# A change to a kernel

A Trainium2 kernel in raw Bass. Each change is traced through the code before it is run; then its result is given, and at the end why.

## The inputs

From the reference program:

~~~python
D_MODEL = 1024
BATCH = 1
SEQ = 512
DEPTH = 2
HEAD_DIM = 64
D_FF = 2816
D_PLE = 256
ATTN_Q_HEADS = 8
ATTN_KV_HEADS = 2
ATTN_GROUP = ATTN_Q_HEADS // ATTN_KV_HEADS
WINDOW = 128
ROPE_THETA = 500000.0
ROPE_DIM = HEAD_DIM // 4
MLSTM_HEADS = 4
MLSTM_CHUNK = 64
MLSTM_CONV = 4
GATE_CAP = 15.0
RWKV_HEADS = 4
RWKV_W_RANK = 64
RWKV_A_RANK = 64
RWKV_G_RANK = 128
RWKV_GN_EPS = 64e-5
NORM_EPS = 1e-6
NEG_INF = -1e30
ATTN_W = ATTN_Q_HEADS * HEAD_DIM
KV_W = ATTN_KV_HEADS * HEAD_DIM
MLSTM_W = MLSTM_HEADS * HEAD_DIM
RWKV_W = RWKV_HEADS * HEAD_DIM
D_MIX = ATTN_W + MLSTM_W + RWKV_W
ATTN_COLS = ATTN_W + 2 * KV_W
MLSTM_COLS = 4 * MLSTM_W + 2 * MLSTM_HEADS
RWKV_COLS = 3 * RWKV_W + RWKV_W_RANK + RWKV_A_RANK + RWKV_G_RANK
D_IN = ATTN_COLS + MLSTM_COLS + RWKV_COLS
DEPTH_2 = 1
N_HEADS_A = 8
N_KV_A = 2
GQA_GROUP = N_HEADS_A // N_KV_A
N_HEADS_B = 8
WIDTH_A = N_HEADS_A * HEAD_DIM
WIDTH_B = N_HEADS_B * HEAD_DIM
KV_WIDTH_A = N_KV_A * HEAD_DIM
CONV_WIDTH = 3
def setup_inputs(seed=0):
    out = dict(first_inputs(seed))
    for name, value in second_inputs(seed + 1).items():
        if name != "x":
            out[name + "_2"] = value
    return out
def setup_inputs(seed=0):
    import zlib
    import numpy as np
    out = dict(_drawn_inputs(seed))
    spreads = {}
    factors = {'attn_sinks': 6.024,
     'mlstm_i_bias': 8.0,
     'rwkv_k_k': 7.556,
     'rwkv_ln_b': 5.182,
     'ln_ffn2_post': 2.792,
     'ln_ple_pre': 3.942,
     'qa_norm_g_2': 8.0,
     'ka_norm_g_2': 8.0,
     'qb_norm_g_2': 6.523,
     'kb_norm_g_2': 8.0,
     'outa_norm_g_2': 4.639,
     'outb_norm_g_2': 4.156,
     'norm2_g_2': 3.239,
     'conv_b_2': 8.0}
    for name, (base, spread) in spreads.items():
        noise = np.random.default_rng([zlib.crc32(name.encode()), seed]).standard_normal(out[name].shape)
        drawn = base * np.exp(spread * noise) if base else spread * noise
        out[name] = __import__('jax').numpy.asarray(drawn.astype(out[name].dtype))
    for name, factor in factors.items():
        out[name] = (out[name] * factor).astype(out[name].dtype)
    return out
~~~

## The kernel

This version passes the check below. Parts that the changes do not touch are left out, as marked.

~~~python
from contextlib import ExitStack
import numpy as np
import concourse.bass as bass
from concourse import mybir
F32 = mybir.dt.float32
I32 = mybir.dt.int32
F32R = mybir.dt.float32r
ACT = mybir.ActivationFunctionType
ALU = mybir.AluOpType
AX = mybir.AxisListType.X
P = 128
S = 512
# ... lines 13 to 19 left out
SLOTS = 4
# ... lines 21 to 33 left out
                  ("ffn2_post", 8), ("ple_pre", 8), ("ple_post", 8), ("conv", 16), ("m_norm", 2), ("mu", 8),
                  ("w0", 2), ("a0", 2), ("k_k", 2), ("k_a", 2), ("r_k", 2), ("ln_w", 2), ("ln_b", 2),
                  ("sinks", 8), ("i_bias", 1), ("f_bias", 1)):
    VEC[_name] = _at
    _at += _n
NVEC = _at
VEC2 = {}
_at = 0
for _name, _n in (("norm1", 8), ("qa", 1), ("ka", 1), ("qb", 1), ("kb", 1), ("outa", 4), ("outb", 4), ("norm2", 8),
                  ("conv", 2 * 4 * KF)):
    VEC2[_name] = _at
    _at += _n
NVEC2 = _at
MATS = ("ident", "ones", "halves", "rope_turn", "swap", "axial_turn", "strict_low", "strict_up", "incl_up", "causal")
class Stage:
    def __init__(self, nc, c, name):
        self.nc, self.c, self.name = nc, c, name
        self.ctx, self.sem_ctx, self.sems = ExitStack(), ExitStack(), []
    def __enter__(self):
        self.ctx.__enter__()
        return self
    def sb(self, name, shape, dt=F32):
        return self.ctx.enter_context(self.nc.sbuf_tensor(f"{self.name}_{name}", shape, dt))
    def sem(self, name):
        s = self.sem_ctx.enter_context(self.nc.semaphore(f"{self.name}_{name}"))
        self.sems.append(s)
        return s
    def zero_stale(self):
        for stage in self.c.stale:
            for s in stage.sems:
                self.nc.gpsimd.sem_clear(s)
    def __exit__(self, *e):
        if e[0] is None:
            self.nc.all_engine_barrier()
            for stage in self.c.stale:
                stage.sem_ctx.close()
            self.c.stale = [self]
        return self.ctx.__exit__(*e)
def settle(nc, c):
    for stage in c.stale:
        for s in stage.sems:
            nc.gpsimd.sem_clear(s)
        stage.sem_ctx.close()
    c.stale = []
    nc.all_engine_barrier()
class Chain:
    def __init__(self, eng, sem):
        self.eng, self.sem, self.n = eng, sem, 0
    def mark(self, ins):
        self.n += 1
        ins.then_inc(self.sem, 1)
    def wait(self):
        if self.n:
            self.eng.wait_ge(self.sem, self.n)
    def link(self, ins):
        self.mark(ins)
        self.wait()
class Chip:
    stale = []
# ... lines 93 to 105 stand in the diff
class Unit:
    def __init__(self, n, slot, after, src):
        self.n, self.slot, self.after, self.src = n, slot, after, src
class Weights:
    def __init__(self, c, raw, sem):
        self.c, self.raw, self.units, self.held = c, raw, [], {}
        self.raw_ready = [sem(f"w_raw_ready{s}") for s in range(SLOTS)]
        self.hi_ready, self.lo_ready, self.done = sem("w_hi_ready"), sem("w_lo_ready"), sem("mm_done")
        self.loaded = self.split = self.rested = 0
    def add(self, src, slot):
        n = len(self.units)
        self.units.append(Unit(n, slot, self.held.get(slot), src))
        self.held[slot] = n
        return n
    def hi(self, n):
        return self.c.space[:, self.units[n].slot, 0, :]
    def lo(self, n):
        return self.c.space[:, self.units[n].slot, 1, :]
    def load_to(self, sp, end):
        while self.loaded < end:
            n = self.loaded
            if n >= SLOTS:
                sp.wait_ge(self.lo_ready, n - SLOTS + 1)
            sp.dma_start(self.raw[:, n % SLOTS, :], self.units[n].src).then_inc(self.raw_ready[n % SLOTS], 16)
            self.loaded += 1
    def hi_to(self, act, nc, end):
        while self.split < end:
            n = self.split
            act.wait_ge(self.raw_ready[n % SLOTS], 16 * (n // SLOTS + 1))
            if self.units[n].after is not None:
                act.wait_ge(self.done, self.units[n].after + 1)
            nc.scalar.copy(self.hi(n), self.raw[:, n % SLOTS, :]).then_inc(self.hi_ready, 1)
            self.split += 1
    def lo_to(self, dve, nc, end):
        while self.rested < end:
            n = self.rested
            dve.wait_ge(self.hi_ready, n + 1)
            nc.vector.tensor_tensor(self.lo(n), self.raw[:, n % SLOTS, :], self.hi(n).bitcast(F32),
                                    ALU.subtract).then_inc(self.lo_ready, 1)
            self.rested += 1
def products_up(nc, c, bank, n, a, b):
    W = c.W
    t = slice(a * P, b * P)
    for k in range(KD):
        cols = slice(k * P, (k + 1) * P)
        for i, (part, moving) in enumerate(((W.hi(n), c.h_hi), (W.hi(n), c.h_lo), (W.lo(n), c.h_hi))):
            m = nc.tensor.matmul(c.ps[:, bank, t], part[:, cols], moving[:, k, t], start=(k == 0 and i == 0),
                                 stop=(k == KD - 1 and i == 2))
    return m
def products_down(nc, c, bank, n, x_hi, x_lo, first, final, halves=(0, 1)):
    W = c.W
    for i, (x, part) in enumerate(((x_hi, W.hi(n)), (x_hi, W.lo(n)), (x_lo, W.hi(n)))):
        for half in halves:
            m = nc.tensor.matmul(c.ps[:, bank + half, :], x, part[:, half * S:(half + 1) * S], start=(first and i == 0),
                                 stop=(final and i == 2))
    return m
def pair(c, bank):
    return c.ps[:, bank:bank + 2, :].rearrange("p b n -> p (b n)")
# ... lines 164 to 233 left out
class Up:
    def __init__(self, c, turn, srcs, slots, order, segments, before=None):
        self.c, self.turn, self.order, self.segments, self.before = c, turn, order, segments, before
        self.u0, self.tiles = len(c.W.units), len(srcs)
        for n, src in enumerate(srcs):
            c.W.add(src, slots[n] if n < EARLY else RING[n % 2])
# ... lines 240 to 243 left out
    def tensor_first(self, pe, nc, turns):
        c = self.c
        for s, (a, b) in enumerate(self.segments):
            for i in range(SLOTS):
                if i == 0:
                    pe.wait_ge(c.h_ready, NT * self.turn.t + b)
                if s == 0:
                    pe.wait_ge(c.W.lo_ready, self.u0 + i + 1)
                    if self.before is not None:
                        self.before(pe, i)
                m = products_up(nc, c, self.bank(i), self.u0 + i, a, b)
# ... lines 255 to 258 left out
    def tensor_tile(self, pe, nc, n):
        c = self.c
        pe.wait_ge(c.W.lo_ready, self.u0 + n + 1)
        if self.before_in_bank(n) is not None:
            self.wait_evacuated(pe, self.before_in_bank(n))
        products_up(nc, c, self.bank(n), self.u0 + n, 0, NT).then_inc(c.W.done, 1)
class Down:
# ... lines 266 to 285 left out
    def tensor_tail(self, pe, nc, operand, turn):
        c = self.c
        first = self.rows - TAIL
# ... lines 289 to 322 left out
class Start:
    def __init__(self, c, a, turn):
        self.c, self.a, self.turn = c, a, turn
    def load(self, sp):
# ... lines 327 to 333 left out
        c.W.load_to(sp, SLOTS)
# ... lines 335 to 349 left out
    def scalar(self, act, nc):
        act.wait_ge(self.c.made, 4)
        for n in range(NT):
# ... lines 353 to 355 left out
            self.c.W.hi_to(act, nc, n + 1)
        self.turn.scalar_hi(act, nc, NT - 1)
        self.c.W.hi_to(act, nc, EARLY)
    def vector(self, dve, nc):
        for n in range(NT):
# ... lines 361 to 363 left out
            self.c.W.lo_to(dve, nc, n + 1)
        self.turn.vector_lo(dve, nc, NT - 1)
        self.c.W.lo_to(dve, nc, EARLY)
# ... lines 367 to 384 left out
        ch.link(nc.vector.tensor_scalar(c.turns, c.ang, 1.0 / TWO_PI, MAGIC, ALU.mult, ALU.add))
        ch.link(nc.vector.tensor_scalar(c.turns, c.turns, MAGIC, None, ALU.subtract))
        for part in (C1, C2, C3):
            ch.link(nc.vector.scalar_tensor_tensor(out=c.ang, in0=c.turns, scalar=-part, in1=c.ang, op0=ALU.mult,
                                                   op1=ALU.add))
        nc.vector.tensor_scalar(c.ang, c.ang, EDGE, -EDGE, ALU.min, ALU.max).then_inc(c.reduced, 1)
class Activations:
    def __init__(self, c):
        self.c = c
        self.free = [c.W.held.get(k // 2) for k in range(KF)]
    def hi(self, k):
        return self.c.space[:, k // 2, 0, (k % 2) * S:(k % 2 + 1) * S]
    def lo(self, k):
        return self.c.space[:, k // 2, 1, (k % 2) * S:(k % 2 + 1) * S]
    def wait_free(self, eng, k):
        if self.free[k] is not None:
            eng.wait_ge(self.c.W.done, self.free[k] + 1)
    def release(self, d0):
        for k in range(KF):
            self.c.W.held[k // 2] = d0 + k
def down_slots():
    return tuple(RING[k % 2] for k in range(KF - TAIL)) + tuple(range(TAIL))
class Ffn(Up):
    def __init__(self, c, turn, w_in, w_out, slots, order=IN_ORDER, segments=PAIRS, before=None):
        super().__init__(c, turn, [w_in[n] for n in range(UP)], slots, order, segments, before)
        self.f0 = c.f_count
        c.f_count += KF
        self.a = Activations(c)
        d0 = len(c.W.units)
        self.a.release(d0)
        self.down = Down(c, [w_out[k] for k in range(KF)], down_slots())
    def wait_evacuated(self, pe, m):
        if m % 2 == 0:
            pe.wait_ge(self.c.silu_ready, self.f0 + m // 2 + 1)
        else:
            pe.wait_ge(self.c.product, self.f0 + m // 2 + 1)
    def operand(self, k, n):
        t = slice(n * P, (n + 1) * P)
        return self.a.hi(k)[:, t], self.a.lo(k)[:, t]
    def free_banks(self, pe, n):
        for m in range(UP - 8, UP):
            if self.bank(m) // 2 == n:
                self.wait_evacuated(pe, m)
    def tensor_rest(self, pe, nc):
        for n in range(SLOTS, UP):
            self.tensor_tile(pe, nc, n)
    def tensor_down(self, pe, nc):
        c = self.c
        ends = [max(m for m in range(UP - 8, UP) if self.bank(m) // 2 == n) for n in range(NT)]
        for k in range(KF - TAIL):
            pe.wait_ge(c.act_ready, self.f0 + k + 1)
            if k == 0:
                self.down.tensor_row(pe, nc, k, self.operand, sorted(range(NT), key=lambda n: ends[n]), self.free_banks)
            else:
                self.down.tensor_row(pe, nc, k, self.operand, range(NT))
        pe.wait_ge(c.act_ready, self.f0 + KF)
    def scalar(self, act, nc):
        c, W = self.c, self.c.W
        W.hi_to(act, nc, self.u0 + EARLY)
        for n in range(UP):
            q = n // 2
            if n >= SLOTS:
                W.hi_to(act, nc, self.u0 + n + 3)
            if n % 2 == 0:
                act.wait_ge(W.done, self.u0 + n + 1)
                if self.f0 + q >= 2:
                    act.wait_ge(c.product, self.f0 + q - 1)
                nc.scalar.activation(c.s[:, q % 2, :], c.ps[:, self.bank(n), :], ACT.Silu).then_inc(c.silu_ready, 1)
            else:
                act.wait_ge(c.product, self.f0 + q + 1)
                self.a.wait_free(act, q)
                nc.scalar.copy(self.a.hi(q), c.p[:, q % 2, :]).then_inc(c.act_hi, 1)
    def vector(self, dve, nc):
        c, W = self.c, self.c.W
        W.lo_to(dve, nc, self.u0 + EARLY)
        for n in range(UP):
            q = n // 2
            if n >= SLOTS:
                W.lo_to(dve, nc, self.u0 + n + 3)
            if n % 2:
                dve.wait_ge(W.done, self.u0 + n + 1)
                dve.wait_ge(c.silu_ready, self.f0 + q + 1)
                nc.vector.tensor_tensor(c.p[:, q % 2, :], c.s[:, q % 2, :], c.ps[:, self.bank(n), :],
                                        ALU.mult).then_inc(c.product, 1)
                dve.wait_ge(c.act_hi, self.f0 + q + 1)
                nc.vector.tensor_tensor(self.a.lo(q), c.p[:, q % 2, :], self.a.hi(q).bitcast(F32),
                                        ALU.subtract).then_inc(c.act_ready, 1)
    def end(self):
        return self.down.d0 + KF
class Proj(Up):
    def __init__(self, c, turn, w_in, tiles, gates, slots, order=IN_ORDER, segments=PAIRS, before=None):
        total = tiles + (1 if gates else 0)
        super().__init__(c, turn, [w_in[n] for n in range(total)], slots, order, segments, before)
        self.plain, self.gates = tiles, gates
        self.s0 = c.stored_count
        c.stored_count += tiles
    def wait_evacuated(self, pe, m):
        pe.wait_ge(self.c.stored, self.s0 + m + 1)
    def end(self):
        return self.u0 + self.tiles
    def tensor_rest(self, pe, nc):
        for n in range(SLOTS, self.tiles):
            self.tensor_tile(pe, nc, n)
    def scalar(self, act, nc):
        c, W = self.c, self.c.W
        W.hi_to(act, nc, self.u0 + EARLY)
        for n in range(self.plain):
            if n >= SLOTS:
                W.hi_to(act, nc, min(self.u0 + n + 3, self.end()))
            act.wait_ge(W.done, self.u0 + n + 1)
            nc.scalar.copy(c.proj[:, n, :], c.ps[:, self.bank(n), :]).then_inc(c.stored, 1)
    def vector(self, dve, nc):
        self.c.W.lo_to(dve, nc, self.end())
class MixProj(Proj):
    def __init__(self, c, turn, w_in, slots):
        super().__init__(c, turn, w_in, MIX_TILES - 1, True, slots)
    def bank(self, n):
        return n if n < SLOTS else n % 2
    def before_in_bank(self, n):
        return n - 2 if n >= SLOTS + 2 else n - 4
    def wait_tile(self, eng, n):
        if R_T <= n < R_T + KD:
            eng.wait_ge(self.mixed, n - R_T + 1)
        elif MQ_T <= n < GATE_T:
            eng.wait_ge(self.convolved, n - MQ_T + 1)
        else:
            eng.wait_ge(self.c.stored, self.s0 + n + 1)
    def wait_evacuated(self, pe, m):
        self.wait_tile(pe, m)
    def place(self, st, l):
        self.vec = self.c.vecs[:, l, :]
        self.own = st.sb("own_share", [P, KD])
        self.own_set, self.mixed = st.sem("own_set"), st.sem("mixed")
        self.tapped, self.convolved = st.sem("tapped"), st.sem("convolved")
    def tap(self, back, n):
        at = VEC["conv"] + 4 * (3 - back) + n - MQ_T
        return self.vec[:, at:at + 1]
    def tensor_with(self, pe, nc, attention, factors):
        for n in range(SLOTS, self.tiles):
            self.tensor_tile(pe, nc, n)
            factors.tensor_before(pe, n)
            attention.tensor_after(pe, nc, n)
            factors.tensor_after(pe, nc, n)
        attention.tensor_end(pe, nc)
    def first_part(self, act, nc, n):
        c, bank = self.c, self.c.ps[:, self.bank(n), :]
        if n == GATE_T:
            return
        if R_T <= n < R_T + KD:
            act.wait_ge(self.own_set, 1)
            m = nc.scalar.activation(c.proj[:, n, :], bank, ACT.Copy, scale=self.own[:, n - R_T:n - R_T + 1])
        elif MQ_T <= n:
            m = nc.scalar.activation(c.y[:, M_QK + n - MQ_T, :], bank, ACT.Copy, scale=self.tap(0, n))
        else:
            m = nc.scalar.copy(c.proj[:, n, :], bank)
        m.then_inc(c.stored, 1)
    def scalar_with(self, act, nc, attention, factors):
        c, W = self.c, self.c.W
        W.hi_to(act, nc, self.u0 + EARLY)
        for n in range(self.tiles):
            act.wait_ge(W.done, self.u0 + n + 1)
            self.first_part(act, nc, n)
            if n >= SLOTS:
                W.hi_to(act, nc, min(self.u0 + n + 3, self.end()))
            factors.scalar_before(act, nc, n)
            attention.scalar_after(act, nc, n)
            factors.scalar_after(act, nc, n)
        attention.scalar_end(act, nc)
    def tokens_before(self, dve, nc, n):
        c, bank = self.c, self.c.ps[:, self.bank(n), :]
        if R_T <= n < R_T + KD:
            u = c.proj[:, n, :]
            dve.wait_ge(c.stored, self.s0 + n + 1)
            nc.vector.scalar_tensor_tensor(out=u[:, 1:S], in0=bank[:, 0:S - 1],
                                           scalar=self.vec[:, VEC["mu"] + n - R_T:VEC["mu"] + n - R_T + 1], in1=u[:, 1:S],
                                           op0=ALU.mult, op1=ALU.add).then_inc(self.mixed, 1)
        if MQ_T <= n < GATE_T:
            u, i = c.y[:, M_QK + n - MQ_T, :], n - MQ_T
            dve.wait_ge(c.stored, self.s0 + n + 1)
            for back in range(1, 4):
                if back > 1:
                    dve.wait_ge(self.tapped, 2 * i + back - 1)
                m = nc.vector.scalar_tensor_tensor(out=u[:, back:S], in0=bank[:, 0:S - back], scalar=self.tap(back, n),
                                                   in1=u[:, back:S], op0=ALU.mult, op1=ALU.add)
                m.then_inc(self.tapped if back < 3 else self.convolved, 1)
    def vector_with(self, dve, nc, attention, factors):
        c, W = self.c, self.c.W
        W.lo_to(dve, nc, self.u0 + EARLY)
        for n in range(SLOTS, self.tiles):
            if n == SLOTS:
                dve.wait_ge(c.consts_loaded, 48)
                dve.wait_ge(W.done, self.u0 + SLOTS)
                nc.vector.tensor_scalar(self.own[:, :], self.vec[:, VEC["mu"]:VEC["mu"] + KD], -1.0, 1.0, ALU.mult,
                                        ALU.add).then_inc(self.own_set, 1)
            self.tokens_before(dve, nc, n)
            W.lo_to(dve, nc, min(self.u0 + n + 3, self.end()))
            factors.vector_before(dve, nc, n)
            attention.vector_after(dve, nc, n)
            factors.vector_after(dve, nc, n)
        dve.wait_ge(W.done, self.end())
        for g in range(2):
            nc.vector.tensor_copy(c.gates[0:4, g, :], c.ps[32 * g:32 * g + 4, self.bank(self.plain), :]).then_inc(c.gates_set, 1)
class MixOut:
    def __init__(self, c, turn, w_out):
        self.c, self.turn = c, turn
        self.o0 = c.o_count
        c.o_count += KD
        self.down = Down(c, [w_out[k] for k in range(KD)], OUT_SLOTS)
        for k in range(KD):
            c.W.held[OPERANDS_AT + k // 2] = self.down.d0 + k
    def hi(self, k):
        return self.c.space[:, OPERANDS_AT + k // 2, 0, (k % 2) * S:(k % 2 + 1) * S]
    def lo(self, k):
        return self.c.space[:, OPERANDS_AT + k // 2, 1, (k % 2) * S:(k % 2 + 1) * S]
    def operand(self, k, n):
        t = slice(n * P, (n + 1) * P)
        return self.hi(k)[:, t], self.lo(k)[:, t]
    def tensor(self, pe, nc):
        c = self.c
        for k in range(KD - TAIL):
            pe.wait_ge(c.y_ready, self.o0 + k + 1)
            self.down.tensor_row(pe, nc, k, self.operand, range(NT))
        pe.wait_ge(c.y_ready, self.o0 + KD)
        self.down.tensor_tail(pe, nc, self.operand, self.turn)
    def scalar(self, act, nc):
        c = self.c
        for k in range(KD):
            nc.scalar.copy(self.hi(k), c.y[:, k, :]).then_inc(c.y_split, 1)
            c.W.hi_to(act, nc, self.down.d0 + k + 1)
        c.W.hi_to(act, nc, self.down.d0 + KD + EARLY - 1)
        turn_scalar(act, nc, self.turn, self.down)
    def vector(self, dve, nc):
        c = self.c
        for k in range(KD):
            dve.wait_ge(c.y_split, self.o0 + k + 1)
            nc.vector.tensor_tensor(self.lo(k), c.y[:, k, :], self.hi(k).bitcast(F32), ALU.subtract).then_inc(c.y_ready, 1)
            c.W.lo_to(dve, nc, self.down.d0 + k + 1)
        c.W.lo_to(dve, nc, self.down.d0 + KD + EARLY - 1)
        turn_vector(dve, nc, self.turn)
class Ple:
    def __init__(self, c, turn_in, turn, w_gate, w_proj, p_t):
        self.c, self.turn_in, self.turn = c, turn_in, turn
        self.g0 = len(c.W.units)
        for n, src in enumerate([w_gate[k] for k in range(KD)] + [w_proj[0], p_t, w_proj[1]]):
            c.W.add(src, PLE_SLOTS[(0, 1, 2, 3, 4, 5, 6, 7, 8, 9, 10)[n]])
        self.p_units, self.pt = (self.g0 + KD, self.g0 + KD + 2), self.g0 + KD + 1
        self.y0 = c.y_count
        c.y_count += 2 * (NT - 1)
        self.l0 = c.ple_count
        c.ple_count += NT
    def end(self):
        return self.g0 + KD + 3
    def gate_bank(self, n):
        return 4 * (n % 2)
    def wait_gate(self, eng, n):
        if n < NT - 1:
            eng.wait_ge(self.c.y_done, self.y0 + 2 * n + 1)
        else:
            eng.wait_ge(self.c.W.done, self.g0 + KD)
# ... lines 644 to 648 left out
    def tensor(self, pe, nc):
        c, W = self.c, self.c.W
        h0, own = NT * self.turn_in.t, NT * self.turn.t
        for n in range(NT):
# ... lines 653 to 657 left out
            for k in range(KD):
                if n == 0:
                    pe.wait_ge(W.lo_ready, self.g0 + k + 1)
                m = products_down(nc, c, self.gate_bank(n), self.g0 + k, c.h_hi[:, k, t], c.h_lo[:, k, t], k == 0,
# ... lines 662 to 686 left out
    def scalar(self, act, nc):
        c = self.c
        for n in range(NT):
# ... lines 690 to 699 left out
            if n == 0:
                c.W.hi_to(act, nc, self.end() + 2)
            if n == 2:
                c.W.hi_to(act, nc, self.end() + EARLY)
        self.turn.scalar_hi(act, nc, NT - 1)
    def vector(self, dve, nc):
        c = self.c
        for n in range(NT):
# ... lines 708 to 716 left out
            if n == 0:
                c.W.lo_to(dve, nc, self.end() + 2)
            if n == 2:
                c.W.lo_to(dve, nc, self.end() + EARLY)
# ... lines 721 to 1008 left out
class RwkvFactors:
# ... lines 1010 to 1030 left out
    def load(self, sp):
        sp.wait_ge(self.c.W.done, self.proj.u0 + SLOTS)
# ... lines 1033 to 2177 left out
class SecondOut(MixOut):
# ... lines 2179 to 2223 left out
    def scalar(self, act, nc):
        c = self.c
        def part(k):
            nc.scalar.activation(self.hi(k), c.y[:, k, :], ACT.Copy,
                                 scale=c.vec2[:, VEC2["outa"] + k:VEC2["outa"] + k + 1]).then_inc(c.y_split, 1)
            c.W.hi_to(act, nc, self.down.d0 + k + 1)
# ... lines 2230 to 2238 left out
        c.W.hi_to(act, nc, self.down.d0 + KD + EARLY - 1)
# ... lines 2240 to 2244 left out
    def vector(self, dve, nc):
        c = self.c
        def part(k):
            dve.wait_ge(c.y_split, self.o0 + k + 1)
            nc.vector.scalar_tensor_tensor(out=self.lo(k), in0=c.y[:, k, :],
                                           scalar=c.vec2[:, VEC2["outa"] + k:VEC2["outa"] + k + 1],
                                           in1=self.hi(k).bitcast(F32), op0=ALU.mult, op1=ALU.subtract).then_inc(c.y_ready, 1)
            c.W.lo_to(dve, nc, self.down.d0 + k + 1)
        for k in range(HT):
            part(k)
        for g in range(2):
            dve.wait_ge(c.squared, HT * (g + 1))
            v = c.squares[:, g * HT:(g + 1) * HT, :]
            nc.vector.tensor_tensor(v[:, 0:2, :], v[:, 0:2, :], v[:, 2:4, :], ALU.add).then_inc(c.folded, 1)
            dve.wait_ge(c.folded, 2 * g + 1)
            nc.vector.tensor_tensor(v[:, 0, :], v[:, 0, :], v[:, 1, :], ALU.add).then_inc(c.folded, 1)
        for k in range(HT, KD):
            part(k)
        dve.wait_ge(c.group_rooted, 1)
        nc.vector.reciprocal(c.group_inv[:, :], c.group_root[:, :]).then_inc(c.group_inverted, 1)
        dve.wait_ge(c.group_inverted, 1)
        for n in range(NT):
            self.wait_first(dve, n)
            nc.vector.scalar_tensor_tensor(out=c.x[:, n, :], in0=pair(c, 2 * n), scalar=c.group_inv[:, n:n + 1],
                                           in1=c.x[:, n, :], op0=ALU.mult, op1=ALU.add).then_inc(c.x_first, 1)
        c.W.lo_to(dve, nc, self.down.d0 + KD + EARLY - 1)
        for n in range(NT):
            self.wait_second(dve, n)
            dve.wait_ge(c.x_first, n + 1)
            nc.vector.scalar_tensor_tensor(out=c.x[:, n, :], in0=pair(c, 2 * n), scalar=c.group_inv[:, NT + n:NT + n + 1],
                                           in1=c.x[:, n, :], op0=ALU.mult, op1=ALU.add).then_inc(c.x_ready, 1)
            self.turn.vector_pre(dve, nc, n)
            if n:
                self.turn.vector_lo(dve, nc, n - 1)
        self.turn.vector_lo(dve, nc, NT - 1)
class ConvFfn(Ffn):
    def tap(self, n, i):
        at = VEC2["conv"] + 4 * n + i
        return self.c.vec2[:, at:at + 1]
    def wait_evacuated(self, pe, m):
        pe.wait_ge(self.c.conv_ready, m + 1)
    def tensor_last(self, pe, nc):
        c, first = self.c, KF - TAIL
        for n in range(NT):
            for half in range(2):
                for k in range(first, KF):
                    if n == 0 and half == 0:
                        pe.wait_ge(c.W.lo_ready, self.down.d0 + k + 1)
                    x_hi, x_lo = self.operand(k, n)
                    m = products_down(nc, c, 2 * n, self.down.d0 + k, x_hi, x_lo, False, k == KF - 1, (half,))
                if (n, half) == (NT - 1, 1):
                    m.then_inc(c.W.done, TAIL)
                else:
                    m.then_inc(c.halves_done, 1)
    def scalar(self, act, nc):
        c, W = self.c, self.c.W
        def first_part(q):
            act.wait_ge(c.product, self.f0 + q + 1)
            self.a.wait_free(act, q)
            nc.scalar.copy(self.a.hi(q), c.conv[:, 2 * q % 4, :]).then_inc(c.act_hi, 1)
        W.hi_to(act, nc, self.u0 + EARLY)
        for n in range(UP):
            q = n // 2
            if n >= SLOTS:
                W.hi_to(act, nc, self.u0 + n + 3)
            act.wait_ge(W.done, self.u0 + n + 1)
            if q >= 2 and n % 2 == 0:
                act.wait_ge(c.act_ready, self.f0 + q - 1)
            elif q >= 2:
                act.wait_ge(c.product, self.f0 + q - 1)
            nc.scalar.activation(c.conv[:, n % 4, :], c.ps[:, self.bank(n), :], ACT.Identity, bias=self.tap(n, 3),
                                 scale=self.tap(n, 1)).then_inc(c.middle, 1)
            if n % 2:
                act.wait_ge(c.conv_ready, n)
                nc.scalar.activation(c.conv[:, 2 * q % 4, :], c.conv[:, 2 * q % 4, :],
                                     ACT.Gelu_apprx_tanh).then_inc(c.gelu_ready, 1)
            elif q:
                first_part(q - 1)
        first_part(KF - 1)
        W.hi_to(act, nc, self.end())
    def vector(self, dve, nc):
        c, W = self.c, self.c.W
        def side_taps(n):
            d, u = c.conv[:, n % 4, :], c.ps[:, self.bank(n), :]
            dve.wait_ge(c.middle, n + 1)
            nc.vector.scalar_tensor_tensor(out=d[:, 1:S], in0=u[:, 0:S - 1], scalar=self.tap(n, 0), in1=d[:, 1:S],
                                           op0=ALU.mult, op1=ALU.add).then_inc(c.side, 1)
            dve.wait_ge(c.side, n + 1)
            nc.vector.scalar_tensor_tensor(out=d[:, 0:S - 1], in0=u[:, 1:S], scalar=self.tap(n, 2), in1=d[:, 0:S - 1],
                                           op0=ALU.mult, op1=ALU.add).then_inc(c.conv_ready, 1)
        def multiply(q):
            gate, value = c.conv[:, 2 * q % 4, :], c.conv[:, (2 * q + 1) % 4, :]
            dve.wait_ge(c.gelu_ready, q + 1)
            dve.wait_ge(c.conv_ready, 2 * q + 2)
            nc.vector.tensor_tensor(gate, gate, value, ALU.mult).then_inc(c.product, 1)
        def rest(q):
            dve.wait_ge(c.act_hi, self.f0 + q + 1)
            nc.vector.tensor_tensor(self.a.lo(q), c.conv[:, 2 * q % 4, :], self.a.hi(q).bitcast(F32),
                                    ALU.subtract).then_inc(c.act_ready, 1)
        W.lo_to(dve, nc, self.u0 + EARLY)
        for n in range(UP):
            q = n // 2
            if n >= SLOTS:
                W.lo_to(dve, nc, self.u0 + n + 3)
            if n % 2 == 0 and q:
                multiply(q - 1)
            if n % 2 and q:
                rest(q - 1)
            side_taps(n)
        multiply(KF - 1)
        rest(KF - 1)
        W.lo_to(dve, nc, self.end())
        for n in range(NT):
            for half in range(2):
                i = 2 * n + half
                if i < 2 * NT - 1:
                    dve.wait_ge(c.halves_done, i + 1)
                else:
                    dve.wait_ge(W.done, self.end())
                cols = slice(half * S, (half + 1) * S)
                nc.vector.tensor_tensor(c.x[:, n, cols], c.x[:, n, cols], c.ps[:, i, :], ALU.add).then_inc(c.result, 1)
    def store(self, sp, out):
        c = self.c
        for n in range(NT):
            for half in range(2):
                cols = slice(half * S, (half + 1) * S)
                sp.wait_ge(c.result, 2 * n + half + 1)
                sp.dma_start(out[n, :, cols], c.x[:, n, cols]).then_inc(c.out_stored, 16)
        sp.wait_ge(c.out_stored, 16 * 2 * NT)
def first_block(nc, c, start, ffn, proj, following, consts):
    with Stage(nc, c, "dense_start") as st:
        attention = WindowAttention(st, c, proj, 0, consts["window_masks"])
        factors = RwkvFactors(st, c, proj, attention, 0, consts["loras"], consts["reset"])
        with nc.Block() as block:
            @block.sync
            def _(sp):
                start.load(sp)
                c.W.load_to(sp, ffn.down.d0 + SLOTS)
                proj.turn.load(sp)
                attention.load(sp, ffn)
                c.W.load_to(sp, proj.u0 + 12)
                factors.load(sp)
                c.W.load_to(sp, following)
                sp.wait_ge(c.consts_loaded, 48)
            @block.gpsimd
            def _(pool):
                st.zero_stale()
                start.gpsimd(pool, nc)
                attention.gpsimd(pool, nc)
                factors.gpsimd(pool, nc)
            @block.tensor
            def _(pe):
                start.tensor(pe, nc)
                ffn.tensor_first(pe, nc, LATE_TURNS)
                ffn.tensor_rest(pe, nc)
                ffn.tensor_down(pe, nc)
                ffn.down.tensor_tail(pe, nc, ffn.operand, proj.turn)
                proj.tensor_first(pe, nc, LATE_TURNS)
                proj.tensor_with(pe, nc, attention, factors)
            @block.scalar
            def _(act):
                start.scalar(act, nc)
                ffn.scalar(act, nc)
                c.W.hi_to(act, nc, ffn.down.d0 + SLOTS)
                start.scalar_tables(act, nc)
                c.W.hi_to(act, nc, ffn.end() + EARLY)
                turn_scalar(act, nc, proj.turn, ffn.down)
                proj.scalar_with(act, nc, attention, factors)
            @block.vector
            def _(dve):
                start.vector(dve, nc)
                ffn.vector(dve, nc)
                start.vector_tables(dve, nc)
                c.W.lo_to(dve, nc, ffn.end() + EARLY)
                turn_vector(dve, nc, proj.turn)
                proj.vector_with(dve, nc, attention, factors)
def middle_block(nc, c, name, mixout, ffn2, ple, ffn1, proj, following, table=None, layer=0, consts=None):
    with Stage(nc, c, name) as st:
        after_ple = ffn1 or proj
        if ffn1 is not None:
            attention = WindowAttention(st, c, proj, layer, consts["window_masks"])
            factors = RwkvFactors(st, c, proj, attention, layer, consts["loras"], consts["reset"])
        with nc.Block() as block:
            @block.sync
            def _(sp):
                ffn2.turn.load(sp)
                c.W.load_to(sp, ffn2.down.d0 + SLOTS)
                ple.turn_in.load(sp)
                c.W.load_to(sp, ple.end())
                ple.turn.load(sp)
                if table is not None:
                    sp.dma_start(c.rope[:, :, :], table).then_inc(c.table_loaded, 16)
                if ffn1 is not None:
                    c.W.load_to(sp, ffn1.down.d0 + SLOTS)
                    proj.turn.load(sp)
                    attention.load(sp, ffn1)
                    c.W.load_to(sp, proj.u0 + 12)
                    factors.load(sp)
                c.W.load_to(sp, following)
                if table is not None:
                    sp.wait_ge(c.table_loaded, 16)
            @block.gpsimd
            def _(pool):
                st.zero_stale()
                if ffn1 is not None:
                    attention.gpsimd(pool, nc)
                    factors.gpsimd(pool, nc)
            @block.tensor
            def _(pe):
                mixout.tensor(pe, nc)
                ffn2.tensor_first(pe, nc, LATE_TURNS)
                ffn2.tensor_rest(pe, nc)
                ffn2.tensor_down(pe, nc)
                ffn2.down.tensor_tail(pe, nc, ffn2.operand, ple.turn_in)
                ple.tensor(pe, nc)
                after_ple.tensor_first(pe, nc, {(0, 1): 3})
                if ffn1 is not None:
                    ffn1.tensor_rest(pe, nc)
                    ffn1.tensor_down(pe, nc)
                    ffn1.down.tensor_tail(pe, nc, ffn1.operand, proj.turn)
                    proj.tensor_first(pe, nc, LATE_TURNS)
                    proj.tensor_with(pe, nc, attention, factors)
                else:
                    proj.tensor_rest(pe, nc)
            @block.scalar
# ... lines 2470 to 2476 stand in the diff
                    ffn1.scalar(act, nc)
                    c.W.hi_to(act, nc, ffn1.end() + EARLY)
                    turn_scalar(act, nc, proj.turn, ffn1.down)
                    proj.scalar_with(act, nc, attention, factors)
                else:
                    proj.scalar(act, nc)
            @block.vector
# ... lines 2484 to 2490 stand in the diff
                    ffn1.vector(dve, nc)
                    c.W.lo_to(dve, nc, ffn1.end() + EARLY)
                    turn_vector(dve, nc, proj.turn)
                    proj.vector_with(dve, nc, attention, factors)
                else:
                    proj.vector(dve, nc)
def last_block(nc, c, out2, conv, out):
    with Stage(nc, c, "dense_end") as st:
        with nc.Block() as block:
            @block.sync
            def _(sp):
                conv.turn.load(sp)
                c.W.load_to(sp, conv.end())
                conv.store(sp, out)
            @block.gpsimd
            def _(pool):
                st.zero_stale()
            @block.tensor
            def _(pe):
                out2.tensor(pe, nc)
                conv.tensor_first(pe, nc, LATE_TURNS)
                conv.tensor_rest(pe, nc)
                conv.tensor_down(pe, nc)
                conv.tensor_last(pe, nc)
            @block.scalar
            def _(act):
                out2.scalar(act, nc)
                conv.scalar(act, nc)
            @block.vector
            def _(dve):
                out2.vector(dve, nc)
                conv.vector(dve, nc)
GAINS, TEMPS = 0, 147456
SPACE_AT, H_AT = 8192, 114688
def place(nc, c, ctx):
    def sb(name, shape, dt=F32):
        return ctx.enter_context(nc.sbuf_tensor(name, shape, dt))
    c.ps = ctx.enter_context(nc.psum_tensor("ps", [P, 8, S], F32))
    c.x = sb("x", [P, NT, D])
    c.mats = sb("mats", [P, len(MATS), P])
    c.mat = {m: c.mats[:, i, :] for i, m in enumerate(MATS)}
    c.vecs, c.vec2 = sb("vecs", [P, DEPTH, NVEC]), sb("vec_2", [P, NVEC2])
    c.eps, c.half_pi, c.freq = sb("eps", [P, 3]), sb("half_pi", [P, 1]), sb("freq", [P, 1])
    c.rope = sb("rope", [P, 2, S])
    c.sums, c.roots, c.inv = sb("sums", [P, 2, NT]), sb("roots", [P, 2, NT]), sb("inv", [P, 2, NT])
    c.group_root, c.group_inv = sb("group_root", [P, 2 * NT]), sb("group_inv", [P, 2 * NT])
    raw = sb("w_raw", [P, SLOTS, D])
    base = -(-nc.sbuf_base // 64) * 64
    c.proj = sb("proj", [P, KEPT_TILES + 8, S])
    def at(name, shape, offset, dt=F32):
        return nc.alloc_sbuf_tensor_at(name, shape, dt, offset=base + offset)
    c.gpost, c.gpre = at("gain_post", [P, D], GAINS), at("gain_pre", [P, D], GAINS + 4096)
    c.space = at("w_space", [P, SPACE + 2, 2, D], SPACE_AT, F32R)
    c.h_hi, c.h_lo = at("h_hi", [P, KD, S], H_AT, F32R), at("h_lo", [P, KD, S], H_AT + 16384, F32R)
    c.squares = at("y_squares", [P, KD, S], H_AT)
    c.gates = at("gates", [4, 2, S], H_AT + 28672)
    c.y = at("y", [P, KD, S], TEMPS)
    c.yg, c.hn = at("y_gained", [P, D], TEMPS), at("h_tokens", [P, D], TEMPS + 4096)
# ... lines 2549 to 2576 left out
def build(nc, a, out):
# ... lines 2578 to 2580 left out
    with ExitStack() as ctx:
        raw = place(nc, c, ctx)
        sem, held = signals(nc, c, ctx)
        c.W = Weights(c, raw, sem)
        turn = Turn(c, 0, None)
        start = Start(c, a, turn)
        ffn1, proj, mixout, ffn2, ple = [], [], [], [], []
        after_ple = {}
        for l in range(DEPTH):
            ffn1.append(Ffn(c, turn, a["w_ffn1_in"][l], a["w_ffn1_out"][l], AFTER_PLE if l else FRESH, **after_ple))
            proj.append(MixProj(c, Turn(c, 4 * l + 1, 4 * l, True), a["w_in"][l], FRESH))
            mixout.append(MixOut(c, Turn(c, 4 * l + 2, 4 * l + 1), a["w_out"][l]))
            ffn2.append(Ffn(c, mixout[l].turn, a["w_ffn2_in"][l], a["w_ffn2_out"][l], AFTER_OUT))
            turn = Turn(c, 4 * l + 4, 4 * l + 3, False, lambda n: 4 * (n % 2))
            ple.append(Ple(c, Turn(c, 4 * l + 3, 4 * l + 2, True), turn, a["w_ple_gate"][l], a["w_ple_proj"][l], a["p"][l]))
            after_ple = {"order": PLE_ORDER, "segments": PAIRS, "before": ple[l].before_next}
        proj_2 = Proj(c, turn, a["w_in_2"], SECOND_TILES, False, AFTER_PLE, **after_ple)
        out2 = SecondOut(c, Turn(c, 4 * DEPTH + 1, None), a["w_out_2"])
        conv = ConvFfn(c, out2.turn, a["w_up_2"], a["w_down_2"], AFTER_OUT)
        first_block(nc, c, start, ffn1[0], proj[0], mixout[0].down.d0 + SLOTS, a)
        for l in range(DEPTH):
# ... lines 2602 to 2604 left out
            if l + 1 < DEPTH:
                middle_block(nc, c, f"dense{l}", mixout[l], ffn2[l], ple[l], ffn1[l + 1], proj[l + 1],
                             mixout[l + 1].down.d0 + SLOTS, None, l + 1, a)
            else:
                middle_block(nc, c, f"dense{l}", mixout[l], ffn2[l], ple[l], None, proj_2, out2.down.d0 + SLOTS, a["axial"])
# ... lines 2610 to 2652 left out
def layouts(inputs):
# ... lines 2654 to 2666 left out
    a["gains_post"] = np.stack([whole(f[f"ln_{n}_post"][l]) for l in range(DEPTH) for n in ("ffn1", "mix", "ffn2", "ple")])
    a["gains_pre"] = np.stack([whole(f[f"ln_{n}_pre"][l]) for l in range(DEPTH) for n in ("ffn1", "mix", "ffn2", "ple")]
                              + [whole(f["norm1_g_2"]), whole(f["norm2_g_2"])])
    vecs = np.zeros((DEPTH, P, NVEC), np.float32)
    for l in range(DEPTH):
        def put(name, cols):
            vecs[l, :cols.shape[0], VEC[name]:VEC[name] + cols.shape[1]] = cols
        for n in ("ffn1", "mix", "ffn2", "ple"):
# ... lines 2675 to 2747 left out
~~~

## The check

Each version is built for the chip and then run in the instruction-level simulator with its race detector on. The run must end, and the outputs must be finite and agree with the reference within bounds. A version can fail by a data race, a semaphore race, a deadlock, NaN or inf, wrong values, a read of memory that it has not written, or a refusal by the build. The simulator fills memory that was never written with NaN and refuses most reads of bytes that still belong to an earlier tile.

## Change 1, to the kernel above

~~~diff
--- before.py
+++ after.py
@@ -93,13 +93,13 @@
 SPACE, RING = 11, (11, 12)
 OPERANDS_AT = 7
 UP = 2 * KF
-TAIL = 4
-EARLY = 6
-FRESH = (4, 5, 6, 7) + RING
-AFTER_OUT = (6,) + RING + (0, 1, 2)
-AFTER_PLE = (9, 10, 4, 5, 6, 7)
+TAIL = 6
+EARLY = 4
+FRESH = (6, 7) + RING
+AFTER_OUT = (6,) + RING + (0,)
+AFTER_PLE = (9, 10, 6, 7)
 OUT_SLOTS = RING + (0, 1, 2, 3, 4, 5)
-PLE_SLOTS = (4, 5, 6, 7, 8) + RING + (0, 1, 2, 3)
+PLE_SLOTS = (6, 7) + RING + (0, 1, 2, 3, 4, 5, 8)
 PAIRS = ((0, 2), (2, 4))
 IN_ORDER = (0, 1, 2, 3, 4, 5, 6, 7)
 PLE_ORDER = (2, 3, 6, 7, 0, 1, 4, 5)
@@ -2470,7 +2470,7 @@
             def _(act):
                 mixout.scalar(act, nc)
                 ffn2.scalar(act, nc)
-                c.W.hi_to(act, nc, ple.g0 + 7)
+                c.W.hi_to(act, nc, ple.g0 + 4)
                 turn_scalar(act, nc, ple.turn_in, ffn2.down, lambda: c.W.hi_to(act, nc, ple.end()))
                 ple.scalar(act, nc)
                 if ffn1 is not None:
@@ -2484,7 +2484,7 @@
             def _(dve):
                 mixout.vector(dve, nc)
                 ffn2.vector(dve, nc)
-                c.W.lo_to(dve, nc, ple.g0 + 7)
+                c.W.lo_to(dve, nc, ple.g0 + 4)
                 turn_vector(dve, nc, ple.turn_in, lambda: c.W.lo_to(dve, nc, ple.end()))
                 ple.vector(dve, nc)
                 if ffn1 is not None:
~~~

### Trace

1. Hunks in diff order.
   - Constants: `TAIL` goes from 4 to 6, which touches `Down`, `down_slots`, `Ffn.tensor_down`, `MixOut.tensor` and `tensor_last`. `EARLY` goes from 6 to 4, which touches every pre-split count written with it and `Up.__init__`. `FRESH`, `AFTER_OUT` and `AFTER_PLE` shrink to four slots, and `PLE_SLOTS` is permuted over slots 6, 7, 11, 12, 0 to 5 and 8.
   - `middle_block` scalar: the pre-split before `turn_scalar` ends at `ple.g0 + 4` instead of `g0 + 7` (semaphore `hi_ready`).
   - `middle_block` vector: the same for `lo_ready`.

2. Sizes. `D_FF` 2816 over 128 gives `KF` = 22 and `UP` = 44. Activation k sits in slot k // 2, so slots 0 to 10 are used, which matches `SPACE` = 11; the ring is slots 11 and 12. The space has 13 slots, and the largest new slot number is 12, so there is no overrun.

3. Do the six tail rows overwrite live activations? `down_slots()` now gives ring slots for rows 0 to 15 and slots 0 to 5 for rows 16 to 21. `release` sets `held[k // 2] = d0 + k`, so slot 0 is held by d0+1 and slot 5 by d0+11. `hi_to` waits on `done` for `units[n].after + 1`, which is at most d0+12, and all of those are ordinary rows. The operands of the tail, activations 16 to 21, are in slots 8 to 10. No overlap remains.

4. Are the slots of the following units free before the tail ends? `FRESH` = (6, 7, 11, 12): slot 6 is held by d0+13, slot 7 by d0+15, slot 11 by row 14 and slot 12 by row 15. All are done before the tail, so `hi_to(ffn.end() + EARLY)` can finish with four units. The first four entries of `PLE_SLOTS` are the same slots, so `g0 + 4` is likewise reachable.

5. `Up.__init__` now sends n >= 4 to `RING[n % 2]`. Tile 4 goes to slot 11 after tile 2, tile 5 to slot 12 after tile 3, and tile 6 to slot 11 after tile 4. The data order is held by `done`. What remains is who splits units 4 and 5, since they are no longer in the pre-split.

6. `Ffn.scalar`, ACT. `W.hi_to(act, nc, self.u0 + EARLY)` covers units 0 to 3. Trips 0 to 3 make no split. In trip 4 `W.hi_to(act, nc, self.u0 + n + 3)` comes first, for units 4, 5 and 6. Unit 4 waits for `done` >= u0+3, unit 5 for u0+4, and unit 6 for u0+5. Unit 4's product needs only its low part, and DVE issues that in its own trip 4 through `lo_to(u0 + 7)` after `hi_ready`. PE can therefore reach tile 4, and the loop moves. A middle trip, n = 20, splits up to unit 22 exactly as before. The last, n = 43, splits up to d0+1.

7. `Proj.scalar` has the same order: `hi_to` for n >= `SLOTS` stands before `act.wait_ge(W.done, self.u0 + n + 1)`. `ConvFfn.scalar` does too. These loops supply unit 4 before they wait for it.

8. `MixProj.scalar_with` is ordered differently:
   `act.wait_ge(W.done, self.u0 + n + 1)`, then `self.first_part(act, nc, n)`, and only then `if n >= SLOTS: W.hi_to(act, nc, min(self.u0 + n + 3, self.end()))`.
   Can trip 4 get past its wait? With `EARLY` = 6, units 4 and 5 had been split ahead, and trip 4 added unit 6. With `EARLY` = 4 the opening `W.hi_to(act, nc, self.u0 + EARLY)` ends at unit 3.

9. By hand in `first_block`. `ffn.end()` is `down.d0 + KF`, which equals `proj.u0`. ACT issues `hi_to(ffn.end() + EARLY)`, so `split` = u0+4. The same call inside `scalar_with` adds nothing. Trips 0, 1, 2 and 3 wait for `done` of u0+1 to u0+4, and `tensor_first` supplies these from units 0 to 3. None of these trips splits a unit, because n < 4. Trip 4 waits for `done` >= u0+5.

10. Who raises `done` to u0+5? PE in `tensor_with`, n = 4, calls `tensor_tile`, whose first line is `pe.wait_ge(c.W.lo_ready, self.u0 + n + 1)`, that is, u0+5. `lo_ready` reaches u0+5 only by `lo_to` for unit 4 on DVE, which first does `dve.wait_ge(self.hi_ready, n + 1)` for that unit. `hi_ready` for unit 4 comes only from `nc.scalar.copy(self.hi(n), ...)` on ACT, and that is queued behind ACT's wait for `done` >= u0+5. The cycle is ACT to PE to DVE to ACT.

11. Could another line split unit 4 in between? `factors.scalar_before`, `attention.scalar_after` and `factors.scalar_after` have unprinted bodies and are called in trips 0 to 3. Every printed split of projection units is made by the block functions or the tile loops, and the explicit `hi_to` in `scalar_with` takes that role. The Trainium skill (ScalarE queue) describes strict FIFO for this engine, so the later copy cannot overtake the wait.

12. Other places. `MixOut.scalar` splits `KD + EARLY - 1`, so only three following units (slots 6, 11, 12), before `turn_scalar`. The fourth, slot 0, is now a tail unit. PE needs it in `tensor_first` at i = 3, so if `LATE_TURNS` turns token tile 3 after that point there is a second cycle; its value is left out. `SecondOut.tensor` is left out as well, so whether it mixes `TAIL` with `HT` = 4 cannot be read. In `Ple`, the lambda now splits seven units, and unit g0+8 needs raw slot reuse after `lo_ready` of g0+4, so ACT depends on DVE's lambda; the placing is unprinted. All three lie in later blocks.

13. Weighing. The slot accounting is consistent and gives no overwrite. The cycle in steps 8 to 10 does not depend on timing, is in the first block, and comes before any of the later doubts. The forecast is that the engines stop at tile 4 of the first mixer projection, a deadlock.

Verdict before the run: it deadlocks (chance of passing: 4 in 100).

### Result

The version deadlocked.

~~~text
DeadlockException: Deadlock detected!
simulate(): machine quiescent with 12 timeline(s) still parked — deadlock:
  Core 0: PE waits for DVE, DVE waits for ACT, ACT waits for PE.
  Core 0: PE is stuck at I-2370 (EventSemaphore, just before kernel.py:152): dense_w_lo_ready (Sem155) is 70 and must be >= 71. DVE I-4210 (TensorTensor, kernel.py:143) would add 1, but DVE is stuck at it; 369 more instructions would add to it.
  Core 0: DVE is stuck at I-4210 (TensorTensor, kernel.py:143): dense_w_hi_ready (Sem154) is 70 and must be >= 71. ACT I-3618 (TensorCopy, kernel.py:137) would add 1, but comes 2 instructions after I-3615, where ACT is stuck; 369 more instructions would add to it.
  Core 0: ACT is stuck at I-3615 (TensorCopy, kernel.py:539): dense_mm_done (Sem156) is 70 and must be >= 71. PE I-2394 (Matmult, kernel.py:152) would add 1, but comes 24 instructions after I-2370, where PE is stuck; 362 more instructions would add to it.
  Core 0: SP is stuck at I-229 (DMACopy, kernel.py:129): dense_w_lo_
~~~

## Trying a fix

Steps 8 to 10 found this. `u0` is 22 + 44 = 66, so `lo_ready`, `hi_ready` and `done` stopping at 70 mean that unit 4 was never split: line 539 needs 71 first. The repair must split it before that wait. Step 12's short pre-splits in `MixOut` and `SecondOut` are mended too.

~~~diff
--- before.py
+++ after.py
@@ -543,8 +543,8 @@
         W.hi_to(act, nc, self.u0 + EARLY)
         for n in range(self.tiles):
+            if n >= SLOTS:
+                W.hi_to(act, nc, min(self.u0 + n + 3, self.end()))
             act.wait_ge(W.done, self.u0 + n + 1)
             self.first_part(act, nc, n)
-            if n >= SLOTS:
-                W.hi_to(act, nc, min(self.u0 + n + 3, self.end()))
             factors.scalar_before(act, nc, n)
             attention.scalar_after(act, nc, n)
@@ -612,6 +612,6 @@
             nc.scalar.copy(self.hi(k), c.y[:, k, :]).then_inc(c.y_split, 1)
             c.W.hi_to(act, nc, self.down.d0 + k + 1)
-        c.W.hi_to(act, nc, self.down.d0 + KD + EARLY - 1)
-        turn_scalar(act, nc, self.turn, self.down)
+        c.W.hi_to(act, nc, self.down.d0 + KD + SLOTS - 1)
+        turn_scalar(act, nc, self.turn, self.down, lambda: c.W.hi_to(act, nc, self.down.d0 + KD + SLOTS))
     def vector(self, dve, nc):
         c = self.c
@@ -620,6 +620,6 @@
             nc.vector.tensor_tensor(self.lo(k), c.y[:, k, :], self.hi(k).bitcast(F32), ALU.subtract).then_inc(c.y_ready, 1)
             c.W.lo_to(dve, nc, self.down.d0 + k + 1)
-        c.W.lo_to(dve, nc, self.down.d0 + KD + EARLY - 1)
-        turn_vector(dve, nc, self.turn)
+        c.W.lo_to(dve, nc, self.down.d0 + KD + SLOTS - 1)
+        turn_vector(dve, nc, self.turn, lambda: c.W.lo_to(dve, nc, self.down.d0 + KD + SLOTS))
 class Ple:
     def __init__(self, c, turn_in, turn, w_gate, w_proj, p_t):
@@ -2237,5 +2237,5 @@
         nc.scalar.activation(c.group_root[:, :], c.ps[:, 7, 0:2 * NT], ACT.Sqrt, bias=c.eps[:, 0:1],
                              scale=2.0 / D).then_inc(c.group_rooted, 1)
-        c.W.hi_to(act, nc, self.down.d0 + KD + EARLY - 1)
+        c.W.hi_to(act, nc, self.down.d0 + KD + SLOTS)
         for n in range(NT):
             self.turn.scalar_pre(act, nc, n)
@@ -2268,5 +2268,5 @@
             nc.vector.scalar_tensor_tensor(out=c.x[:, n, :], in0=pair(c, 2 * n), scalar=c.group_inv[:, n:n + 1],
                                            in1=c.x[:, n, :], op0=ALU.mult, op1=ALU.add).then_inc(c.x_first, 1)
-        c.W.lo_to(dve, nc, self.down.d0 + KD + EARLY - 1)
+        c.W.lo_to(dve, nc, self.down.d0 + KD + SLOTS)
         for n in range(NT):
             self.wait_second(dve, n)
~~~

In trip 4 ACT now copies units 4 and 5 before it waits for tile 4. From there unit n + 2 waits only for unit n, the same count as the evacuation, so the cycle opens. `MixOut` splits its fourth following unit through the callback that `Ple` already uses. The remaining risk is hidden code: the callback's place, `SecondOut.tensor` with `TAIL` above `HT`, and the seven units split in `Ple`'s callback. Chance of passing: 48 in 100.

The patched version passed the check.

The run confirms the cure on ACT: unit n + 2 is split before tile n's wait. It was not run on a chip. Evacuation of tile n now queues behind that copy. No run tested the `MixOut` and `SecondOut` hunks alone; they guess at the left-out turn code and `SecondOut.tensor`, and "mended too" is unproven. Step 12 names a short pre-split in `MixOut` only, not in `SecondOut`. "Waits only for unit n" is false: `hi_to` also waits for `raw_ready`.

## Why change 1 failed

An in-order engine must not queue a weight's split behind its own wait for the product made from that weight. This follows from the code's wait order and from the strict FIFO that the Trainium skill (TensorE: Matmul & The Clock Gate) gives for ScalarE's queue, so a chip would hang too. Before the change `EARLY` = 6 had units 4 and 5 split ahead of the loop, and each later trip split two tiles ahead.

The trace in hindsight. The forecast was right, by the real cause. Steps 8 to 10 decided it.

Step 5 is false in "Tile 4 goes to slot 11 after tile 2, tile 5 to slot 12 after tile 3": that holds for `FRESH`, but under `AFTER_OUT` = (6, 11, 12, 0) they follow tiles 1 and 2, and under `AFTER_PLE` = (9, 10, 6, 7) they follow the `Ple` units g0+2 and g0+3. Step 6 carries this over in "Unit 4 waits for `done` >= u0+3, unit 5 for u0+4", where `ffn2` has u0+2 and u0+3. Step 6 is also false as written in "Unit 4's product needs only its low part": `products_up` reads both parts, and PE waits only on `lo_ready` because the low part is made after the high one. None of these changes the verdict.

Step 11 rested partly on unprinted bodies; the message confirms it. Of step 12's doubts, the seven units in the `Ple` callback and the possible mixing of `TAIL` with `HT` caused no failure in the patched version, which leaves that code as it was. The patched version changes the fourth unit's split after `MixOut` and `SecondOut`.

To carry over. When a prefetch depth shrinks, run each consumer loop at the first tile that is no longer prefetched, and check that this tile's own refill stands before, not after, the same in-order engine's wait for that tile's product.
